# A change to a kernel

A Trainium2 kernel in raw Bass for eight cores. Each change is traced through the code before it is run; then its result is given, and at the end why.

## The inputs

From the reference program:

~~~python
D_MODEL = 1024
BATCH = 8
SEQ = 2048
DEPTH = 1
GRID_W = 64
CTX_LEN = 256
CONV_W = 512
CONV_K = 3
N_HEADS = 8
N_KV_HEADS = 2
HEAD_DIM = 64
ATT_W = N_HEADS * HEAD_DIM
KV_W = N_KV_HEADS * HEAD_DIM
WINDOW = 128
BLOCK = 128
ROPE_BASE = 10000.0
N_GROUPS = 4
EXPERTS_PER_GROUP = 8
N_EXPERTS = N_GROUPS * EXPERTS_PER_GROUP
TOP_K = 2
EXPERT_FF = 256
N_MOD = 6
NORM_EPS = 1e-6
NEG_INF = -1e30
IN_SIZES = (CONV_W, CONV_W, CONV_W, ATT_W, KV_W, KV_W, D_MODEL, D_MODEL)
IN_COLS = sum(IN_SIZES)
KV_OFF = 3 * CONV_W + ATT_W
kernel_name = 'hybrid_shortconv_swa_hmoe_dit_block'
def setup_inputs(seed: int = 0) -> dict:
    key = jax.random.key(seed)
    ks = jax.random.split(key, 24)
    f32 = jnp.float32
    D = D_MODEL
    def nrm(k, shape, scale):
        return jax.random.normal(k, shape, f32) * scale
    return {
        'x': nrm(ks[0], (BATCH, SEQ, D), 1.0),
        'c': nrm(ks[1], (BATCH, D), 1.0),
        'ctx': nrm(ks[2], (BATCH, CTX_LEN, D), 1.0),
        'c_ctx': nrm(ks[3], (D,), 1.0),
        'w_ada': nrm(ks[4], (DEPTH, D, N_MOD * D), 0.5 * D ** -0.5),
        'b_ada': nrm(ks[5], (DEPTH, N_MOD * D), 0.02),
        'norm1_g': 1.0 + nrm(ks[6], (DEPTH, D), 0.01),
        'w_in': nrm(ks[7], (DEPTH, D, IN_COLS), D ** -0.5),
        'w_conv': nrm(ks[8], (DEPTH, CONV_K, CONV_W), CONV_K ** -0.5),
        'b_conv': nrm(ks[9], (DEPTH, CONV_W), 0.02),
        'w_a': nrm(ks[10], (DEPTH, CONV_W, D), CONV_W ** -0.5),
        'w_b': nrm(ks[11], (DEPTH, ATT_W, D), ATT_W ** -0.5),
        'sink': nrm(ks[12], (DEPTH, N_HEADS), 0.5),
        'w_o': nrm(ks[13], (DEPTH, D, D), D ** -0.5),
        'norm2_g': 1.0 + nrm(ks[14], (DEPTH, D), 0.01),
        'w_group': nrm(ks[15], (DEPTH, D, N_GROUPS), D ** -0.5),
        'b_group': nrm(ks[16], (DEPTH, N_GROUPS), 0.01),
        'w_router': nrm(ks[17], (DEPTH, D, N_EXPERTS), D ** -0.5),
        'b_router': nrm(ks[18], (DEPTH, N_EXPERTS), 0.01),
        'w_up': nrm(ks[19], (DEPTH, N_EXPERTS, D, 2 * EXPERT_FF), D ** -0.5),
        'w_down': nrm(ks[20], (DEPTH, N_EXPERTS, EXPERT_FF, D), EXPERT_FF ** -0.5),
        'final_g': 1.0 + nrm(ks[21], (D,), 0.01),
    }
~~~

## The kernel

This version passes the check below. Parts that the changes do not touch are left out, as marked.

~~~python
import heapq
from contextlib import ExitStack
import numpy as np
import concourse.bass as bass
import concourse.bacc as bacc
import concourse.mybir as mybir
from concourse.bass_utils import run_bass_kernel_spmd
F32 = mybir.dt.float32
BF16 = mybir.dt.bfloat16
I32 = mybir.dt.int32
ALU = mybir.AluOpType
AF = mybir.ActivationFunctionType
AX = mybir.AxisListType
L = 2048
CTX = 256
D = 1024
NE = 32
BIG = 1.0e30
CAP = 256
NDYN = 15
NBLK = NE + NDYN
NRING = 6
OOBV = 1 << 20
NRC = 352
SBW = 53200
WINDOW = 300
class Sched:
    ENGS = ("pe", "act", "dve", "pool", "sp")
    def __init__(self, nc, stack):
        self.nc = nc
        self.stack = stack
        self.ops = []
        self.esem = {e: stack.enter_context(nc.semaphore("sem_" + e)) for e in self.ENGS}
        self.dsems = {}
        self.lw = np.full(SBW, -1, dtype=np.int64)
        self.lr = {e: np.full(SBW, -1, dtype=np.int64) for e in self.ENGS}
        self.dreads = []
        self.res = {}
        self.cache = {}
    def _dsem(self, key):
        if key not in self.dsems:
            self.dsems[key] = self.stack.enter_context(self.nc.semaphore("dsem_%d" % len(self.dsems)))
        return self.dsems[key]
    def _where(self, a):
# ... lines 45 to 61 left out
        return None, got
    def _cost(self, eng, outs, dma, cost, fast):
        if dma is not None:
            return (0.9 if eng == "pool" else 0.1), (cost or 0.0)
# ... lines 66 to 77 left out
        return 0.12 + n / 900.0, 0.0
    def op(self, eng, fn, reads=(), writes=(), dma=None, cost=None, fast=False):
        oid = len(self.ops)
        deps = set()
        rd, wr = [], []
        for a in reads:
            k, c = self._where(a)
            if k is not None and k[0] == "psum":
                wr.append((k, c))
            else:
                rd.append((k, c))
        for a in writes:
            wr.append(self._where(a))
        for k, c in rd:
            if k is None:
                deps.update(np.unique(self.lw[c]).tolist())
            else:
                st = self.res.get(k)
                if st is not None and st[0] is not None:
                    deps.add(st[0])
        for k, c in wr:
            if k is None:
                deps.update(np.unique(self.lw[c]).tolist())
                for e in self.ENGS:
                    deps.update(np.unique(self.lr[e][c]).tolist())
                lo, hi = c[0], c[-1]
                for o, oc in self.dreads:
                    if oc[0] <= hi and oc[-1] >= lo and o not in deps and np.isin(oc, c, assume_unique=True).any():
                        deps.add(o)
            else:
                st = self.res.get(k)
                if st is not None:
                    if st[0] is not None:
                        deps.add(st[0])
                    deps.update(st[1])
        deps.discard(-1)
        self.ops.append(dict(eng=eng, fn=fn, deps=deps, dma=dma, sig=False, cost=self._cost(eng, writes, dma, cost, fast)))
        for k, c in rd:
            if k is None:
                if dma is not None:
                    self.dreads.append((oid, c))
                else:
                    self.lr[eng][c] = oid
            else:
                self.res.setdefault(k, [None, []])[1].append(oid)
        for k, c in wr:
            if k is None:
                self.lw[c] = oid
            else:
                self.res[k] = [oid, []]
        return oid
# ... lines 129 to 146 left out
        def finish(i, end):
            o = ops[i]
            o["end"] = end
            for s_ in succ[i]:
                same = ops[s_]["eng"] == o["eng"] and o["dma"] is None
                at[s_] = max(at[s_], end + (0.02 if same else lat))
                left[s_] -= 1
                if left[s_] == 0:
                    heapq.heappush(ev, (at[s_], 0, s_))
        def rates(t):
            act_ = [r for r in rings if rings[r][0] and rings[r][0][0][2] <= t + 1e-9]
            if len(act_) == 2:
                return {r: rings[r][1] for r in act_}
            return {r: 1.0 for r in act_}
# ... lines 161 to 179 left out
        def next_dma(t):
            best = None
            rt = rates(t)
            for r in rings:
                q = rings[r][0]
                if q:
                    c = t + q[0][1] / rt[r] if r in rt else q[0][2]
                    best = c if best is None else min(best, c)
            return best
# ... lines 189 to 279 left out
        def semof(k):
            return self.esem[k[1]] if k[0] == "e" else self._dsem(k[1])
# ... lines 282 to 291 left out
                def body(eng, lst=lst, fin=fin):
                    for waits, o in lst:
                        for k, v in waits:
                            eng.wait_ge(semof(k), v)
                        ins = o["fn"](eng)
                        if o["tick"] is not None:
                            k, v = o["tick"]
                            ins.then_inc(semof(k), 16 if k[0] == "d" else 1)
                    for k, v in fin:
                        eng.wait_ge(semof(k), v)
                getattr(block, handles[e])(body)
def weave(main, side):
    tm = float(sum(c for c, _ in main)) or 1.0
    ts = float(sum(c for c, _ in side)) or 1.0
    done_m, done_s, j = 0.0, 0.0, 0
    for c, f in main:
        while j < len(side) and done_s / ts <= done_m / tm:
            side[j][1]()
            done_s += side[j][0]
            j += 1
        f()
        done_m += c
    while j < len(side):
        side[j][1]()
        j += 1
def build_program():
    nc = bacc.Bacc("TRN2", target_bir_lowering=False)
    def DIN(n, s):
        return nc.dram_tensor(n, list(s), F32, kind="ExternalInput").ap()
# ... lines 321 to 331 left out
    hd_d = nc.dram_tensor("hd", [L, D], BF16).ap()
    yd_d = nc.dram_tensor("yd", [2 * L, D], BF16).ap()
    out_d = nc.dram_tensor("out", [L, D], F32, kind="ExternalOutput").ap()
    with ExitStack() as st:
        sb = st.enter_context(nc.sbuf_tensor("sb", [128, SBW], F32))
        ps = [st.enter_context(nc.psum_tensor("ps%d" % i, [128, 512], F32)) for i in range(8)]
        S = Sched(nc, st)
        def view(off, n, dt=F32):
            assert off % 4 == 0
            if dt == BF16:
                return sb[:, off // 4:(off + 2 * n) // 4].bitcast(BF16)
            v = sb[:, off // 4:off // 4 + n]
            return v if dt == F32 else v.bitcast(dt)
        top = [0]
        def alloc(nbytes):
            o = top[0]
            top[0] += nbytes
            assert top[0] <= SBW * 4, top[0]
            return o
        def const(n, dt=F32):
            es = 2 if dt == BF16 else 4
            return view(alloc(n * es), n, dt)
# ... lines 354 to 359 left out
        toki = [const(2 * n_, I32).rearrange("p (s n) -> p s n", n=n_) for n_ in (NE, NDYN)]
        eidi = const(2 * NDYN, I32); dsm = const(16); rb = const(432, BF16)
        HT0 = alloc(36864)
        HT = [view(HT0 + c * 8192, 4096, BF16).rearrange("p (k n) -> p k n", n=512) for c in range(4)]
        HT.append(view(HT0 + 32768, 2048, BF16).rearrange("p (k n) -> p k n", n=256))
        QO0 = alloc(16384)
        QO = [view(QO0 + c * 4096, 2048, BF16).rearrange("p (j n) -> p j n", n=512) for c in range(4)]
        UC0 = alloc(16400)
        UC = view(UC0, 8200, BF16).rearrange("p (j n) -> p j n", n=2050)
# ... lines 369 to 397 left out
        def slot(i, n=512):
            return view(wbytes[i], 4096, BF16).rearrange("p (k n) -> p k n", n=n)
        def slotf(i):
            return view(wbytes[i], 4096, BF16)
# ... lines 402 to 415 left out
        HX = HT0 + 32768
# ... lines 417 to 420 left out
        def x1t(t):
            c, i = divmod(t, 4)
            if i < 2:
                return view(HT0 + c * 8192 + i * 4096, 1024).rearrange("p (a n) -> p a n", n=256)
            if i == 2:
                return view(QO0 + c * 4096, 1024).rearrange("p (a n) -> p a n", n=256)
            return UCf[:, :, c * 256:(c + 1) * 256]
        def q4(a):
            return a.rearrange("p (a n) -> p a n", n=256)
        def nbytes(a):
            n = 4
            for _, k_ in [tuple(d) for d in a.ap]:
                n *= k_
            return n
        def gdma(out, in_, key, reads=(), also=()):
            S.op("pool", lambda e: e.dma_start(out=out, in_=in_), reads=reads, writes=[out] + list(also), dma=key, cost=nbytes(out) / 340e3)
        def sdma(out, in_, key, reads=(), also=()):
            S.op("sp", lambda e: e.dma_start(out=out, in_=in_), reads=reads, writes=[out] + list(also), dma=key, cost=nbytes(out) / 300e3)
        def mm(out, lst, reads):
            def fn(e):
                ins = None
                for (o, l, r, s0, s1) in lst:
                    ins = e.matmul(o, lhsT=l, rhs=r, start=s0, stop=s1)
                return ins
            us = 0.0
            for (o, l, r, s0, s1) in lst:
                n = 1
                for _, k_ in [tuple(d) for d in o.ap][1:]:
                    n *= k_
                us += max(n, 128) * (4 if r.dtype == F32 else 1) / 2350.0
            S.op("pe", fn, reads=reads, writes=[out], cost=us)
        def act(out, in_, func, scale=1.0, extra=(), accum=None):
            w = [out] + ([accum] if accum is not None else [])
            if accum is None:
                S.op("act", lambda e: e.activation(out=out, in_=in_, func=func, scale=scale), reads=[in_] + list(extra), writes=w)
            else:
                S.op("act", lambda e: e.activation(out=out, in_=in_, func=func, accum_out=accum), reads=[in_], writes=w)
        def tt(out, a, b, op, eng="dve"):
            S.op(eng, lambda e: e.tensor_tensor(out=out, in0=a, in1=b, op=op), reads=[a, b], writes=[out])
        def ttb(out, a, b, op, rd):
            S.op("dve", lambda e: e.tensor_tensor(out=out, in0=a, in1=b, op=op), reads=rd, writes=[out])
        def ts(out, a, s1, s2, o0, o1=None, rd=(), eng="dve"):
            if o1 is None:
                S.op(eng, lambda e: e.tensor_scalar(out=out, in0=a, scalar1=s1, scalar2=None, op0=o0), reads=[a] + list(rd), writes=[out])
            else:
                S.op(eng, lambda e: e.tensor_scalar(out=out, in0=a, scalar1=s1, scalar2=s2, op0=o0, op1=o1), reads=[a] + list(rd), writes=[out])
        def stt(out, a, s, b, o0, o1, rd=(), eng="dve"):
            S.op(eng, lambda e: e.scalar_tensor_tensor(out=out, in0=a, scalar=s, in1=b, op0=o0, op1=o1), reads=[a, b] + list(rd), writes=[out])
        def cpy(out, a, eng="dve"):
            S.op(eng, lambda e: e.tensor_copy(out=out, in_=a), reads=[a], writes=[out], fast=a.dtype == BF16)
        def recip(out, a):
            S.op("dve", lambda e: e.reciprocal(out=out, in_=a), reads=[a], writes=[out])
        pools = {}
        def setpool(name, banks):
            pools[name] = [list(banks), 0]
        def bank(name):
            p = pools[name]
            b = p[0][p[1] % len(p[0])]
            p[1] += 1
            return ps[b]
# ... lines 481 to 485 left out
        def x_load(t):
            src = x_d[t * 128:(t + 1) * 128, :] if t < 16 else ctx_d[(t - 16) * 128:(t - 15) * 128, :]
            sdma(xs[t % 6], src, ("xs", t % 6), also=[("xl", t)])
# ... lines 489 to 502 left out
        def late_loads():
            gdma(C2, c2_d, "c_c2", [("xl", 5)]); gdma(S2, s2_d, "c_s2", [("xl", 5)])
        def late_loads2():
            gdma(slotf(6), wsl_d[2], ("w", 6), [("xl", 13)])
        def late_loads3():
            gdma(slotf(7), wsl_d[3], ("w", 7), [("xl", 17)])
            gdma(m01, m01_d, "c_m01", [("xl", 17)])
            gdma(wrt.rearrange("p k n -> p (k n)"), wrt_d, "c_wrt", [("xl", 17)])
            gdma(rb, rb_d, "c_rb", [("xl", 17)])
# ... lines 512 to 536 left out
        def n1_sq(t):
            act(junk, xs[t % 6], AF.Square, accum=ss[:, t:t + 1])
        def rs_a(rs, s_):
            ts(rs, s_, 1.0 / D, 1e-6, ALU.mult, ALU.add)
            act(rs, rs, AF.Sqrt)
# ... lines 542 to 551 left out
            def fn(e):
                ins = None
                for k in range(8):
                    ins = e.transpose(psb[:, k * 128:(k + 1) * 128], x2[:, k * 128:(k + 1) * 128], identb)
                return ins
            S.op("pe", fn, reads=[x2, identb], writes=[b_[:]], cost=0.6)
            return b_
        def n1_copy(t, b_):
            src = b_[:, :].bitcast(BF16).rearrange("p (k n) -> p k n", n=128)
            cc_, tc = (t // 4, t % 4) if t < 16 else (4, t - 16)
            dst = HT[cc_][:, :, tc * 128:(tc + 1) * 128]
            if t % 2 == 0:
                act(dst, src, AF.Copy)
            else:
                cpy(dst, src)
        def n1_step(t):
            def f():
                n1_sq(t)
                rs_a(rstd[:, t:t + 1], ss[:, t:t + 1])
                recip(rstd[:, t:t + 1], rstd[:, t:t + 1])
                n1_copy(t, n1_apply(t))
            return f
        def cx_step(c, j):
            def f():
                w_ = cxw[j // 2]; jj = j % 2
                bA = bank("main"); bB = bank("main")
                mm(bA[:], [(bA[:], w_[:, k, 2 * jj * 128:(2 * jj + 1) * 128], HT[c][:, k, :], k == 0, k == 7) for k in range(8)],
                   [w_[:, :, 2 * jj * 128:(2 * jj + 1) * 128], HT[c]])
                mm(bB[:], [(bB[:], w_[:, k, (2 * jj + 1) * 128:(2 * jj + 2) * 128], HT[c][:, k, :], k == 0, k == 7) for k in range(8)],
                   [w_[:, :, (2 * jj + 1) * 128:(2 * jj + 2) * 128], HT[c]])
                act(tmpA[j % 2], bA[:], AF.Copy)
                tt(UC[:, j, 1 + c * 512:1 + (c + 1) * 512], bB[:], tmpA[j % 2], ALU.mult)
            return f
        _ru = [0]
        def proj_step(w_, c, dst):
            def f():
                i = _ru[0] % 2
                _ru[0] += 1
                bA = bank("main")
                mm(bA[:], [(bA[:], w_[:, k, :], HT[c][:, k, :], k == 0, k == 7) for k in range(8)], [w_, HT[c]])
                act(qr[i], bA[:], AF.Copy)
                bB = bank("main")
                mm(bB[:], [(bB[:], pmb, qr[i], True, True)], [pmb, qr[i]])
                cs = slice(c * 512, (c + 1) * 512)
                tt(tmpA[i], bA[:], C2[:, cs], ALU.mult)
                tt(tmpB[i], bB[:], S2[:, cs], ALU.mult)
                tt(dst, tmpA[i], tmpB[i], ALU.add)
            return f
        def v_step(tiles):
            def f():
                bV = bank("main")
                lst = []
                for i, t in enumerate(tiles):
                    h_ = HT[t // 4]; o = (t % 4) * 128
                    for k in range(8):
                        lst.append((bV[:, i * 128:(i + 1) * 128], h_[:, k, o:o + 128], kvw[:, k, 128:256], k == 0, k == 7))
                mm(bV[:], lst, [HT[tiles[0] // 4], kvw[:, :, 128:256]])
                n = len(tiles)
                src = bV[:, 0:n * 128].rearrange("p (t v d) -> p t v d", v=2, d=64)
                dst = Vx[:, tiles[0]:tiles[0] + n, :].rearrange("p t (v d) -> p t v d", d=65)[:, :, :, 0:64]
                act(dst, src, AF.Copy)
            return f
        for t in range(4):
            n1_step(t)()
        late_loads()
        for pc in (0, 2049):
            v_ = UC[:, :, pc:pc + 1]
            S.op("dve", lambda e, v_=v_: e.memset(v_, 0.0), writes=[v_])
        for c in range(4):
            main = [(3.4, cx_step(c, j)) for j in range(4)]
# ... lines 622 to 629 left out
        mm(bK[:], [(bK[:, 0:256], kvw[:, k, 0:128], HT[4][:, k, :], k == 0, k == 7) for k in range(8)], [kvw[:, :, 0:128], HT[4]])
        act(kT[:, 2048:2304], bK[:, 0:256], AF.Copy)
        v_step([16, 17])()
        wsb = [wsx[0], wsx[1], view(P0 + 2048, 4096, BF16)]
        def mod2_load(n):
            i = n % 2 if n < 6 else 2
            gdma(wsb[i], wad_d[4 + n], ("wsx", i))
        act(esb, esb, AF.Exp)
        gdma(slotf(0), wab_d[0], ("w", 0), [("xl", 17)]); gdma(slotf(1), wab_d[1], ("w", 1), [("xl", 17)])
        gdma(slotf(2), wsl_d[4], ("w", 2), [("xl", 17)]); gdma(slotf(3), wsl_d[6], ("w", 3), [("xl", 17)])
        gdma(slotf(4), wsl_d[5], ("w", 4), [("xl", 17)]); gdma(slotf(5), wsl_d[7], ("w", 5), [("xl", 17)])
        def mod2_step(n):
            def f():
                mod2_load(n)
                w2 = wsb[n % 2 if n < 6 else 2]
                w_ = w2.rearrange("p (k n) -> p k n", n=512)
                b_ = bank("misc")
                lst = []
                for j in range(4):
                    for k in range(8):
                        lst.append((b_[:, j:j + 1], w_[:, k, j * 128:(j + 1) * 128], scb1[:, k:k + 1], k == 0, k == 7))
                mm(b_[:], lst, [w2, scb1])
                tt(mod2T[:, n * 4:(n + 1) * 4], b_[:, 0:4], b2T[:, n * 4:(n + 1) * 4], ALU.add)
            return f
        def expand(vecT, dst, scale=1.0):
            for h in range(2):
                b_ = bank("misc")
                mm(b_[:], [(b_[:, j * 128:(j + 1) * 128], vecT[:, h * 4 + j:h * 4 + j + 1].to_broadcast([128, 128]), identf, True, True)
                           for j in range(4)], [vecT, identf])
                act(dst[:, h * 512:(h + 1) * 512], b_[:], AF.Copy, scale=scale)
        def mod2_finish():
            stt(a2T, mod2T[:, 16:24], 1.0, ng2T, ALU.add, ALU.mult)
            expand(mod2T[:, 0:8], G1, scale=0.5)
        def n2_vectors():
            expand(a2T, A2b)
            expand(mod2T[:, 8:16], B2b)
# ... lines 666 to 672 left out
            def f():
                i = _cv[0] % 2
                _cv[0] += 1
                t_ = cvt[i]
                o0 = c * 512
                ts(t_, UC[:, j, o0:o0 + 512], wcs[:, j * 3:j * 3 + 1], bcs[:, j:j + 1], ALU.mult, ALU.add, rd=[wcs, bcs])
                stt(t_, UC[:, j, o0 + 1:o0 + 513], wcs[:, j * 3 + 1:j * 3 + 2], t_, ALU.mult, ALU.add, rd=[wcs])
                stt(t_, UC[:, j, o0 + 2:o0 + 514], wcs[:, j * 3 + 2:j * 3 + 3], t_, ALU.mult, ALU.add, rd=[wcs])
                b_ = bank("main")
                mm(b_[:], [(b_[:], bw[:, k, j * 128:(j + 1) * 128], HT[c][:, k, :], k == 0, k == 7) for k in range(8)],
                   [bw[:, :, j * 128:(j + 1) * 128], HT[c]])
                tt(UC[:, j, o0:o0 + 512], b_[:], t_, ALU.mult)
# ... lines 685 to 700 left out
        def sc_step(u, i):
            def f():
# ... lines 703 to 708 left out
                p_ = Pbs[u["pb"]][:, i, :]
                act(p_, b_[:], AF.Exp, scale=0.125)
                if mk is not None:
                    p4 = p_.rearrange("p (b n) -> p b n", n=128)
                    m_ = m01[:, mk * 128:(mk + 1) * 128]
                    S.op("pool", lambda e: e.tensor_tensor(out=p4, in0=p4, in1=m_.unsqueeze(1).to_broadcast([128, 4, 128]), op=ALU.mult),
                         reads=[p_, m_], writes=[p_])
            return f
        def pv_step(u):
            def f():
# ... lines 719 to 732 left out
                ot = otm[u["n"] % 2].rearrange("p (j v d) -> p j v d", v=2, d=64)[:, :, kvh, :]
                S.op("dve", lambda e: e.tensor_tensor(out=ot, in0=O4[:, :, 0:64], in1=d_[:, 4:8].unsqueeze(2).to_broadcast([128, 4, 64]), op=ALU.mult),
                     reads=[b_[:], d_[:, 4:8]], writes=[ot])
            return f
        def tr_step(n):
            def f():
                ot = otm[n % 2]
                b_ = bank("misc")
                psb = b_[:, :].bitcast(BF16)
                S.op("pe", lambda e: [e.transpose(psb[:, j * 128:(j + 1) * 128], ot[:, j * 128:(j + 1) * 128], identb) for j in range(4)][-1],
                     reads=[ot, identb], writes=[b_[:]], cost=0.3)
                act(QO[n // 4][:, :, (n % 4) * 128:(n % 4 + 1) * 128], psb[:, 0:512].rearrange("p (j n) -> p j n", n=128), AF.Copy)
            return f
        def att_steps(cs):
            out = []
            for u in [u for c in cs for u in att_units(c)]:
                out += [(0.62, sc_step(u, k)) for k in range(len(u["kts"]))]
                out.append((0.3, pv_step(u)))
                if u["kvh"] == 1:
                    out.append((0.3, tr_step(u["n"])))
            return out
# ... lines 754 to 762 left out
        def fold_step(q):
            def f():
                h, k2 = divmod(q, 4)
                s_ = wst[q % 2]
                sdma(s_, wo_d[h, :, k2 * 1024:(k2 + 1) * 1024], ("wst", q % 2))
                g_ = G1[:, h * 512:(h + 1) * 512]
                ttb(wov[h][:, 2 * k2:2 * k2 + 2, :], s_.rearrange("p (k n) -> p k n", n=512), g_.unsqueeze(1).to_broadcast([128, 2, 512]), ALU.mult, [s_, g_])
            return f
# ... lines 771 to 773 left out
        def gate_step(c, oc):
            def f():
                os_ = slice(oc * 128, (oc + 1) * 128); gs = slice((oc % 4) * 128, (oc % 4 + 1) * 128)
                tv = []
                for (g_, w_, src) in ((ga[oc // 4], wav, UC[:, :, c * 512:(c + 1) * 512]), (gb[oc // 4], wbv, QO[c])):
# ... lines 779 to 782 left out
                    _ta[0] += 1
                    act(t_, bG[:], AF.Tanh, scale=0.5)
                    stt(t_, t_, 1.0, bY[:], ALU.add, ALU.mult)
                    tv.append(t_)
                tt(mT[c % 2][:, oc, :], tv[0], tv[1], ALU.add)
            return f
        def x1_load(c):
            for t in range(4 * c, 4 * c + 4):
                sdma(x1t(t), x_d[t * 128:(t + 1) * 128, :].rearrange("p (a n) -> p a n", n=256), ("x1", t), also=[("x1", t)])
        def wo_step(t):
            def f():
                c, i = divmod(t, 4)
                for h in range(2):
                    b_ = bank("main")
                    m_ = mT[c % 2][:, :, i * 128:(i + 1) * 128]
                    mm(b_[:], [(b_[:], m_[:, k, :], wov[h][:, k, :], k == 0, k == 7) for k in range(8)], [m_, wov[h]])
                    xv = x1t(t)[:, 2 * h:2 * h + 2, :]
                    tt(xv, xv, q4(b_[:]), ALU.add)
                act(q4(junkw), x1t(t), AF.Square, accum=ss2[:, t:t + 1])
            return f
        def rstd2_step(t0, n):
            def f():
                r_ = rstd2[:, t0:t0 + n]
                rs_a(r_, ss2[:, t0:t0 + n])
                recip(r_, r_)
            return f
        def xhb(t):
            return xh[t % 4] if t >= 12 else xh[t % 2]
        def n2_apply(t):
            def f():
                xb = xhb(t)
                stt(q4(t1f), x1t(t), rstd2[:, t:t + 1], q4(A2b), ALU.mult, ALU.mult, rd=[rstd2[:, t:t + 1]])
                tt(xb, t1f, B2b, ALU.add)
                S.op("sp", lambda e: e.dma_start(out=hd_d[t * 128:(t + 1) * 128, :], in_=xb), reads=[xb], writes=[("hd", t)], dma=("hd", t % 4), cost=0.9)
            return f
        def n2_tr(t):
            def f():
                b_ = bank("misc")
                psb = b_[:, :].bitcast(BF16)
                x2 = xhb(t)
                def fn(e):
                    ins = None
                    for k in range(8):
                        ins = e.transpose(psb[:, k * 128:(k + 1) * 128], x2[:, k * 128:(k + 1) * 128], identb)
                    return ins
                S.op("pe", fn, reads=[x2, identb], writes=[b_[:]], cost=0.6)
                act(hTt[t % 2], psb.rearrange("p (k n) -> p k n", n=128), AF.Copy)
            return f
        def n2_route(t):
            def f():
                b_ = bank("misc")
                mm(b_[:], [(b_[:, 0:36], hTt[t % 2][:, k, :], wrt[:, k, :], k == 0, k == 7) for k in range(8)], [hTt[t % 2], wrt])
                tt(lg[:, t, :], b_[:, 0:36], brtb, ALU.add)
            return f
        def n2_steps(c):
            ts_ = list(range(4 * c, 4 * c + 4))
            out = [(0.5, rstd2_step(4 * c, 4))]
            for i in range(6):
                if i < 4:
                    out.append((2.0, n2_apply(ts_[i])))
                if 1 <= i <= 4:
                    out.append((1.0, n2_tr(ts_[i - 1])))
                if i >= 2:
                    out.append((0.5, n2_route(ts_[i - 2])))
            return out
# ... lines 848 to 854 left out
        NI = len(items)
# ... lines 856 to 858 left out
        wuv = [r[:, 0:4096].rearrange("p (k n) -> p k n", n=512) for r in ring]
        wdv = [r[:, 4096:6144].rearrange("p (f n) -> p f n", n=1024) for r in ring]
        def W(i, after=()):
            kind, n = items[i]
            r_ = ring[i % NRING]
            if kind == "s":
                gdma(r_, wex_d[n], ("wr", i % NRING), after)
            else:
                def fn(e):
                    v = e.value_load(eidi[0:1, n:n + 1], min_val=0, max_val=NE - 1)
                    c = e.value_load(eidi[0:1, NDYN + n:NDYN + n + 1], min_val=0, max_val=1)
                    return e.dma_start(out=r_, in_=wex_d[bass.ds(v, 1)].rearrange("a p n -> (a p) n"), cond=c > 0)
                S.op("pool", fn, reads=[eidi], writes=[r_], dma=("wr", i % NRING), cost=0.05)
        i32r = rc[:, 0:32]; thr7 = rc[:, 32:39]; acst = rc[:, 39:41]; tcst = rc[:, 41:57]
        one32 = rc[:, 89:121]; i15 = rc[:, 121:136]
# ... lines 874 to 876 left out
        r_M = view(R0 + 2048, 512, BF16).rearrange("p (t n) -> p t n", n=32)
        gsh = view(R0 + 3072, 64).rearrange("p (t n) -> p t n", n=4)
        sm = view(R0 + 3328, 160).rearrange("p (a t) -> p a t", t=16)
        rk = view(R0 + 3968, 32).rearrange("p (k t) -> p k t", t=16)
# ... lines 881 to 884 left out
        _oh = [0]
        def red(out, a, op, cost=0.6):
            S.op("dve", lambda e: e.tensor_reduce(out=out, in_=a, axis=AX.X, op=op), reads=[a], writes=[out], cost=cost)
        def argmax_onehot(src, tmp, oh_, m_, x_, nt, ncol):
            bc = lambda a: a.unsqueeze(2).to_broadcast([128, nt, ncol])
            io = i32r[:, 0:ncol].unsqueeze(1).to_broadcast([128, nt, ncol])
            red(m_, src, ALU.max, 0.25)
            ttb(tmp, src, bc(m_), ALU.is_equal, [src, m_])
            S.op("dve", lambda e: e.scalar_tensor_tensor(out=tmp, in0=tmp, scalar=-64.0, in1=io, op0=ALU.mult, op1=ALU.add), reads=[tmp, i32r], writes=[tmp])
            red(x_, tmp, ALU.min, 0.25)
            ttb(oh_, tmp, bc(x_), ALU.is_equal, [tmp, x_])
        def route_steps(c):
            tl = slice(4 * c, 4 * c + 4)
            smc = lambda a: sm[:, a, tl]
            def pick():
                lgg = lg[:, tl, 0:4]; lge = lg[:, tl, 4:36]
                ml = tm32[0]; tmp = tm32[1]
                argmax_onehot(lgg, gtm[:, 0], gtm[:, 1], smc(0), smc(1), 4, 4)
                ttb(gsh[:, tl, :], lgg, smc(0).unsqueeze(2).to_broadcast([128, 4, 4]), ALU.subtract, [lgg, smc(0)])
                ts(gtm[:, 1], gtm[:, 1], BIG, -BIG, ALU.mult, ALU.add)
                ttb(ml.rearrange("p t (g n) -> p t g n", n=8), lge.rearrange("p t (g n) -> p t g n", n=8),
                    gtm[:, 1].unsqueeze(3).to_broadcast([128, 4, 4, 8]), ALU.add, [lge, gtm[:, 1]])
                argmax_onehot(ml, tmp, Kh[0][:, tl, :], smc(2), smc(3), 4, 32)
                stt(ml, Kh[0][:, tl, :], -BIG, ml, ALU.mult, ALU.add)
                argmax_onehot(ml, tmp, Kh[1][:, tl, :], smc(4), smc(5), 4, 32)
                tt(r_M[:, tl, :], Kh[0][:, tl, :], Kh[1][:, tl, :], ALU.add)
            def rank():
                bR = bank("main")
                o4 = bR[:, 0:128].rearrange("p (t n) -> p t n", n=32)
                lst = [(o4, ustr, r_M[:, tl, :], True, False)]
                for t in range(4 * c):
                    lst.append((o4, ones1, r_M[:, t:t + 1, :].to_broadcast([128, 4, 32]), False, False))
                for t in range(3):
                    lst.append((o4[:, t + 1:4, :], ones1, r_M[:, 4 * c + t:4 * c + t + 1, :].to_broadcast([128, 3 - t, 32]), False, t == 2))
                mm(bR[:], lst, [rb, ones1, r_M[:, 0:4 * c + 4, :]])
                for k in range(2):
                    tmp = tm32[1 + k]
                    ttb(tmp, o4, Kh[k][:, tl, :], ALU.mult, [bR[:], Kh[k][:, tl, :]])
                    red(rk[:, k, tl], tmp, ALU.add, 0.25)
                    ob = OBs[c % 2]
                    ts(ob[:, :, k, 0:32], Kh[k][:, tl, :], acst[:, k:k + 1], None, ALU.mult, rd=[acst])
                    ttb(ob[:, :, k, 32:64], Kh[k][:, tl, :], tcst[:, tl].unsqueeze(2).to_broadcast([128, 4, 32]), ALU.mult, [Kh[k][:, tl, :], tcst])
            def table():
                for t in range(4):
                    for k in range(2):
                        o_ = oh[_oh[0] % 6]
                        _oh[0] += 1
                        ob = OBs[c % 2][:, t, k, :]
                        r_ = rk[:, k, 4 * c + t:4 * c + t + 1]
                        S.op("dve", lambda e, o_=o_, r_=r_: e.tensor_scalar(out=o_, in0=i256, scalar1=r_, scalar2=None, op0=ALU.is_equal),
                             reads=[rb, r_], writes=[o_], cost=0.22)
                        first = c == 0 and t == 0 and k == 0
                        last = c == 3 and t == 3 and k == 1
                        mm(tbank[:], [(tbank[0:64, 0:256], ob, o_, first, last)], [o_, ob])
            return [(4.0, pick), (2.0, rank), (2.5, table)]
        gs_ = lambda c: [(5.1, gate_step(c, oc)) for oc in range(8)]
        weave(gs_(0), att_steps((2,)))
        x1_load(0)
        weave(gs_(1), att_steps((3,)) + [(1.0, fold_step(q)) for q in range(8)])
        x1_load(1)
        setpool("main", range(5))
        tbank = ps[5]
        for t in range(0, 4):
            wo_step(t)()
        weave(gs_(2), [(2.5, mod2_step(6)), (2.5, mod2_step(7))] + n2_steps(0) + [(3.4, wo_step(t)) for t in range(4, 8)] + route_steps(0) + n2_steps(1))
        x1_load(2)
        for t in range(8, 12):
            wo_step(t)()
        weave(gs_(3), n2_steps(2) + route_steps(1) + route_steps(2))
        x1_load(3)
        for i in range(4):
            W(i, [("x1", 15)])
        for t in range(12, 17):
            if t < 16:
                wo_step(t)()
                rstd2_step(t, 1)()
                n2_apply(t)()
            if t > 12:
                n2_tr(t - 1)()
                n2_route(t - 1)()
        for s_ in route_steps(3):
            s_[1]()
        W(4, [("hd", 15)]); W(5, [("hd", 15)])
        XG0 = CS0
        OB0 = CS0 + 16384
        YL0 = M0 + 8192
        X0 = Z1 + 10880
        def slot_rows(tbk, n, ro, to, o):
            tb = view(o, 256)[0:2 * n, :]
            ab = view(o + 1024, 128).rearrange("p (s n) -> p s n", n=64)
            e0 = view(o + 1536, 2 * n).rearrange("p (s n) -> p s n", n=n)
            cpy(tb, tbk[0:2 * n, 0:256])
            S.op("pe", lambda e: [e.transpose(tbk[:, 256 + s_ * 64:256 + s_ * 64 + 2 * n], tb[:, s_ * 128:(s_ + 1) * 128], identf[0:2 * n, 0:2 * n]) for s_ in range(2)][-1],
                 reads=[tb, identf], writes=[tbk[:]], cost=0.5)
            ab2 = ab[:, :, 0:2 * n]
            cpy(ab2, tbk[:, 256:384].rearrange("p (s n) -> p s n", n=64)[:, :, 0:2 * n])
            a1 = ab[:, :, 0:n]; a2 = ab[:, :, n:2 * n]
            ts(e0, a2, 0.0, float(OOBV), ALU.is_equal, ALU.mult)
            stt(a1, a2, 256.0, a1, ALU.mult, ALU.add)
            stt(ro, a1, -256.0, e0, ALU.add, ALU.add)
            ts(to, ro, 1, None, ALU.logical_shift_right)
        slot_rows(tbank, NE, rowi[0], toki[0], X0)
        G2b = view(X0 + 11264, 1024, BF16)
        bG2 = ps[7]
        for h in range(2):
            mm(bG2[:], [(bG2[:, j * 128:(j + 1) * 128], mod2T[:, 24 + h * 4 + j:25 + h * 4 + j].to_broadcast([128, 128]), identf, True, True) for j in range(4)],
               [mod2T, identf])
            act(G2b[:, h * 512:(h + 1) * 512], bG2[:], AF.Copy)
        def gates():
            act(gsh, gsh, AF.Exp)
            g_ = sm[:, 6, :]; d_ = sm[:, 7, :]; s_ = sm[:, 8, :]
            red(g_, gsh, ALU.add, 0.25)
            recip(g_, g_)
            tt(d_, sm[:, 4, :], sm[:, 2, :], ALU.subtract)
            act(d_, d_, AF.Exp)
            ts(s_, d_, 1.0, None, ALU.add)
            recip(s_, s_)
            tt(g12[:, 0, :], s_, g_, ALU.mult)
            tt(g12[:, 1, :], g12[:, 0, :], d_, ALU.mult)
            gf = g12.rearrange("p k t -> p (k t)")
            gbf = view(OV0, 32, BF16); gr = view(OV0 + 64, 32)
            cpy(gbf, gf); cpy(gp[:, 0, :], gbf)
            tt(gr, gf, gp[:, 0, :], ALU.subtract)
            cpy(gbf, gr); cpy(gp[:, 1, :], gbf)
            tt(gp[:, 2, :], gr, gp[:, 1, :], ALU.subtract)
        OV0 = OB0 + 8192
        gates()
        ovt = view(OV0, 96).rearrange("p (a n) -> p a n", n=32)
        rki = view(OV0 + 384, 96, I32).rearrange("p (a n) -> p a n", n=32)
        rkf = view(OV0 + 768, 64).rearrange("p (a n) -> p a n", n=32)
        blk = view(OV0 + 1024, 32)
        eidf = view(OV0 + 1152, NDYN)
        big = view(OV0 + 1280, 512)
        ov7 = big[:, 0:224].rearrange("p (e j) -> p e j", j=7)
        cm15 = big[:, 0:480].rearrange("p (j e) -> p j e", e=32)
        b3 = big.rearrange("p (t n) -> p t n", n=32)
        OB15 = view(Z1 + 4224, 480, BF16).rearrange("p (i n) -> p i n", n=NDYN)
        OBV15 = view(Z1 + 5184, 960, BF16).rearrange("p (i n) -> p i n", n=2 * NDYN)
        bO = ps[7]
        def over_a():
            mm(bO[:], [(bO[:, 0:32], ones1, r_M[:, t, :], t == 0, t == 15) for t in range(16)], [ones1, r_M])
            ttb(ov7, bO[:, 0:32].unsqueeze(2).to_broadcast([128, 32, 7]), thr7.unsqueeze(1).to_broadcast([128, 32, 7]), ALU.is_gt, [bO[:], thr7])
            red(ovt[:, 0, :], ov7, ALU.add)
            S.op("dve", lambda e: e.tensor_tensor_scan(out=ovt[:, 1, :], data0=one32, data1=ovt[:, 0, :], initial=0.0, op0=ALU.mult, op1=ALU.add),
                 reads=[one32, ovt[:, 0, :]], writes=[ovt[:, 1, :]])
            tt(ovt[:, 2, :], ovt[:, 1, :], ovt[:, 0, :], ALU.subtract)
            ttb(cm15, ovt[:, 1, :].unsqueeze(1).to_broadcast([128, NDYN, 32]), i15.unsqueeze(2).to_broadcast([128, NDYN, 32]), ALU.is_le, [ovt[:, 1, :], i15])
            red(eidf, cm15, ALU.add)
            ts(eidi[0:1, 0:NDYN], eidf[0:1, :], float(NE - 1), None, ALU.min)
            ts(eidi[0:1, NDYN:2 * NDYN], eidf[0:1, :], float(NE) - 0.5, None, ALU.is_lt)
        def over_b():
            rf = rk.rearrange("p k t -> p (k t)")
            cpy(rki[:, 0, :], rf)
            ts(rki[:, 1, :], rki[:, 0, :], 8, None, ALU.logical_shift_right)
            ts(rki[:, 2, :], rki[:, 0, :], 255, None, ALU.bitwise_and)
            cpy(rkf, rki[:, 1:3, :])
            for k in range(2):
                ttb(b3, Kh[k], ovt[:, 2, :].unsqueeze(1).to_broadcast([128, 16, 32]), ALU.mult, [Kh[k], ovt[:, 2, :]])
                red(blk[:, k * 16:(k + 1) * 16], b3, ALU.add)
            tt(blk, blk, rkf[:, 0, :], ALU.add)
            stt(blk, rkf[:, 0, :], 0.5, blk, ALU.is_gt, ALU.mult)
            ts(blk, blk, -1.0, None, ALU.add)
            ttb(OB15, i15.unsqueeze(1).to_broadcast([128, 32, NDYN]), blk.unsqueeze(2).to_broadcast([128, 32, NDYN]), ALU.is_equal, [i15, blk])
            for k in range(2):
                ks = slice(k * 16, (k + 1) * 16)
                ts(OBV15[:, ks, 0:NDYN], OB15[:, ks, :], acst[:, k:k + 1], None, ALU.mult, rd=[acst])
                ttb(OBV15[:, ks, NDYN:2 * NDYN], OB15[:, ks, :], tcst.unsqueeze(2).to_broadcast([128, 16, NDYN]), ALU.mult, [OB15[:, ks, :], tcst])
        def over_c(q):
            def f():
                for i in range(8 * q, 8 * q + 8):
                    o_ = oh[_oh[0] % 6]
                    _oh[0] += 1
                    r_ = rkf[:, 1, i:i + 1]
                    S.op("dve", lambda e, o_=o_, r_=r_: e.tensor_scalar(out=o_, in0=i256, scalar1=r_, scalar2=None, op0=ALU.is_equal),
                         reads=[rb, r_], writes=[o_], cost=0.22)
                    mm(bO[:], [(bO[0:2 * NDYN, 0:256], OBV15[:, i, :], o_, i == 0, i == 31)], [o_, OBV15[:, i, :]])
            return f
        over_at = {0: [over_a], 1: [over_b]}
        for q in range(4):
            over_at[2 + q // 2] = over_at.get(2 + q // 2, []) + [over_c(q)]
        over_at[3].append(lambda: slot_rows(bO, NDYN, rowi[1], toki[1], OV0 + 1280))
        XG = [view(XG0 + i * 2048, 1024, BF16) for i in range(8)]
        xg_all = view(XG0, 8192, BF16)
        S.op("pool", lambda e: e.memset(xg_all, 0.0), writes=[xg_all])
        YB = [view(OB0 + i * 2048, 1024, BF16) for i in range(4)] + [view(YL0 + i * 2048, 1024, BF16) for i in range(4)]
        FGt = view(Z1 + 4096, 1024)
        XT = [view(X0 + i * 4096, 2048, BF16).rearrange("p (k n) -> p k n", n=256) for i in range(2)]
        acT = [view(X0 + 8192 + i * 1024, 512, BF16).rearrange("p (f n) -> p f n", n=256) for i in range(2)]
        sab = [view(X0 + 10240 + i * 512, 256, BF16) for i in range(2)]
        junk2 = [view(Z1 + i * 2048, 1024, BF16) for i in range(2)]
        hdk = [("hd", t) for t in range(16)]
        def G(i):
            for s in range(2):
                x_ = XG[(i % 4) * 2 + s]
                kd, n = items[i]
                ix = toki[0 if kd == "s" else 1][:, s, n:n + 1]
                S.op("pool", lambda e, x_=x_, ix=ix: e.indirect_dma_start(
                    out=x_, out_offset=None, in_=hd_d, in_offset=bass.IndirectOffsetOnAxis(ap=ix, axis=0), bounds_check=L - 1, oob_is_err=False),
                    reads=hdk + [ix], writes=[x_], dma=("XG", i % 4, s), cost=0.8 if items[i][0] == "s" else 0.05)
        def T(i):
            for s in range(2):
                x_ = XG[(i % 4) * 2 + s]
                psb = ps[s][:, :].bitcast(BF16)
                def fn(e, x_=x_, psb=psb):
                    ins = None
                    for k in range(8):
                        ins = e.transpose(psb[:, k * 128:(k + 1) * 128], x_[:, k * 128:(k + 1) * 128], identb)
                    return ins
                S.op("pe", fn, reads=[x_, identb], writes=[ps[s][:]], cost=0.5)
                cpy(XT[i % 2][:, :, s * 128:(s + 1) * 128], psb.rearrange("p (k n) -> p k n", n=128))
        def U(i):
            r = i % NRING
            for j in range(2):
                b = ps[2 + j]
                lst = []
                for a_ in range(2):
                    for k in range(8):
                        lst.append((b[:, a_ * 256:(a_ + 1) * 256], wuv[r][:, k, a_ * 256 + j * 128:a_ * 256 + (j + 1) * 128], XT[i % 2][:, k, :], k == 0, k == 7))
                mm(b[:], lst, [wuv[r], XT[i % 2]])
                act(sab[j], b[:, 0:256], AF.Silu)
                tt(acT[i % 2][:, j, :], b[:, 256:512], sab[j], ALU.mult)
        def F(i):
            r = i % NRING
            S.op("dve", lambda e: e.tensor_tensor(out=wdv[r], in0=wdv[r], in1=G2b.unsqueeze(1).to_broadcast([128, 2, 1024]), op=ALU.mult),
                 reads=[wdv[r], G2b], writes=[wdv[r]], cost=1.2)
        def Dn(i):
            r = i % NRING
            for s in range(2):
                yb = YB[(i % 4) * 2 + s]
                for h in range(2):
                    b = ps[4 + (i * 4 + s * 2 + h) % 3]
                    a_ = acT[i % 2][:, :, s * 128:(s + 1) * 128]
                    w_ = wdv[r][:, :, h * 512:(h + 1) * 512]
                    mm(b[:], [(b[:], a_[:, f, :], w_[:, f, :], f == 0, f == 1) for f in range(2)], [a_, w_])
                    act(yb[:, h * 512:(h + 1) * 512], b[:], AF.Copy)
        def O(i):
            for s in range(2):
                q = (i % 4) * 2 + s
                kd, n = items[i]
                ix = rowi[0 if kd == "s" else 1][:, s, n:n + 1]
                S.op("pool", lambda e, q=q, ix=ix: e.indirect_dma_start(
                    out=yd_d, out_offset=bass.IndirectOffsetOnAxis(ap=ix, axis=0),
                    in_=YB[q], in_offset=None, bounds_check=2 * L - 1, oob_is_err=False),
                    reads=[YB[q], ix], writes=[("yd", i, s)], dma=("YB", q), cost=0.8 if items[i][0] == "s" else 0.05)
        for i in range(4):
            G(i)
        T(0)
        for i in range(NI + 1):
            if i < NI:
                U(i)
            if i + 1 < NI:
                T(i + 1)
            if i < NI:
                F(i)
            for f_ in over_at.get(i, []):
                f_()
            if i >= 1:
                Dn(i - 1)
                O(i - 1)
            if i == 0:
                G(4)
            if i == 12:
                sdma(FGt, fg_d.partition_broadcast(128), 'c_fg')
            if i + 5 < NI:
                G(i + 5)
            if i >= 1 and i - 1 + NRING < NI:
                W(i - 1 + NRING)
        NYT = 8
        YT = [view(W1 + i * 4096, 2048, BF16).rearrange("p (k n) -> p k n", n=1024) for i in range(NYT)]
        ydk = [("yd", i, s) for i in range(NI) for s in range(2)]
        def yload(t):
            y_ = YT[t % NYT]
            S.op("sp", lambda e: e.dma_start(out=y_, in_=yd_d[t * 256:(t + 1) * 256, :].rearrange("(p k) n -> p k n", k=2)),
                 reads=ydk, writes=[y_], dma=("YT", t % NYT), cost=1.7)
        for t in range(NYT):
            yload(t)
        dgs = [view(o, 768, BF16).rearrange("p (k a n) -> p k a n", k=2, n=128) for o in (OV0, OV0 + 1536, HX, HX + 1536)]
        setpool("main", range(8))
        def diag_step(t):
            for k_ in range(2):
                for a_ in range(3):
                    g_ = gp[:, a_, k_ * 16 + t:k_ * 16 + t + 1]
                    act(dgs[t % 4][:, k_, a_, :], identb, AF.Copy, scale=g_, extra=[g_])
        def sum_step(t):
            dg = dgs[t % 4]; y_ = YT[t % NYT]
            for h in range(2):
                b_ = bank("main")
                mm(b_[:], [(b_[:], dg[:, k_, a_, :], y_[:, k_, h * 512:(h + 1) * 512], k_ + a_ == 0, k_ + a_ == 3) for k_ in range(2) for a_ in range(3)], [dg, y_])
                xv = x1t(t)[:, 2 * h:2 * h + 2, :]
                tt(xv, xv, q4(b_[:]), ALU.add)
            if t + NYT < 16:
                yload(t + NYT)
            act(q4(junk2[t % 2]), x1t(t), AF.Square, accum=ss3[:, t:t + 1])
        def out_step(t0, t1):
            r_ = rstd3[:, t0:t1]
            rs_a(r_, ss3[:, t0:t1])
            recip(r_, r_)
            for u in range(t0, t1):
                xu = x1t(u)
                stt(xu, xu, rstd3[:, u:u + 1], q4(FGt), ALU.mult, ALU.mult, rd=[rstd3[:, u:u + 1]])
                S.op("sp", lambda e, u=u, xu=xu: e.dma_start(out=out_d[u * 128:(u + 1) * 128, :].rearrange("p (a n) -> p a n", n=256), in_=xu),
                     reads=[xu], writes=[("out", u)], dma=("out", u % 4), cost=1.7)
        for t in range(4):
            diag_step(t)
# ... lines 1189 to 1200 left out
def _host_consts():
# ... lines 1202 to 1205 left out
    col = (tok % 64).astype(np.float32)
    ang = np.concatenate([row[:, None] * inv_freq[None, :], col[:, None] * inv_freq[None, :]], axis=1).astype(np.float32)
    cos = np.cos(ang).astype(np.float32); sin = np.sin(ang).astype(np.float32)
    p = np.arange(128)
# ... lines 1210 to 1215 left out
    m_next = (j <= i).astype(np.float32)
    m01 = np.concatenate([m_prev, m_next], axis=1)
    m_ = np.arange(128)
    swm = (m_ // 64) * 64 + ((m_ % 64) + 32) % 64
# ... lines 1220 to 1222 left out
def _kslot(w, nk):
    n = w.shape[1]
    return np.ascontiguousarray(w.reshape(nk, 128, n).transpose(1, 0, 2).reshape(128, nk * n))
def _in_slots(w):
    b0, cg0, xin0, q0, k0, ga0, gb0 = 0, 512, 1024, 1536, 2048, 2304, 3328
    r = lambda o, n: list(range(o, o + n))
    cx = []
    for j in range(4):
        cx += r(cg0 + j * 128, 128) + r(xin0 + j * 128, 128)
    q = []
    for j in range(4):
        q += r(q0 + j * 64, 64) + r(q0 + (4 + j) * 64, 64)
    sets = [cx[:512], cx[512:], q, r(b0, 512), r(ga0, 512), r(ga0 + 512, 512), r(gb0, 512), r(gb0 + 512, 512)]
    return np.stack([_kslot(w[:, s], 8) for s in sets]), _kslot(w[:, r(k0, 256)], 8)
def _expert_rows(wu, wd):
    a = wu.reshape(NE, 8, 128, 512).transpose(0, 2, 1, 3).reshape(NE, 128, 4096)
    b = wd.reshape(NE, 2, 128, D).transpose(0, 2, 1, 3).reshape(NE, 128, 2048)
    return np.ascontiguousarray(np.concatenate([a, b], axis=2))
def _route_consts():
    rc = np.zeros((128, NRC), dtype=np.float32)
# ... lines 1243 to 1256 left out
_NC_CACHE = {}
def kernel(x, c, ctx, c_ctx, w_ada, b_ada, norm1_g, w_in, w_conv, b_conv, w_a, w_b, sink, w_o,
# ... lines 1259 to 1268 left out
    w_b0 = f(w_b)[0]
    wb_rows = np.concatenate([w_b0[o:o + 64] for j in range(4) for o in (j * 64, (4 + j) * 64)], axis=0)
    w_o0 = f(w_o)[0]
    rc, rb = _route_consts()
    shared = dict(
# ... lines 1274 to 1282 left out
        sinkp=f(sink)[0],
        wrt=_kslot(np.concatenate([f(w_group)[0], f(w_router)[0]], axis=1), 8),
        brt=np.ascontiguousarray(np.concatenate([f(b_group)[0], f(b_router)[0]], axis=0)),
        wex=_expert_rows(f(w_up)[0], f(w_down)[0]), rc=rc, rb=rb,
        c2=c2, s2=s2, ident=ident, m01=m01, pm=pm,
# ... lines 1288 to 1290 left out
    for b in range(8):
        m = dict(shared)
        m["x"] = x[b]
        m["ctx"] = ctx[b]
        m["cc"] = np.ascontiguousarray(np.concatenate([c[b].reshape(8, 128).T, cct], axis=1))
        in_maps.append(m)
    res = run_bass_kernel_spmd(nc, in_maps, core_ids=list(range(8)))
    return np.stack([np.asarray(res.results[b]["out"], dtype=np.float32) for b in range(8)], axis=0)
~~~

## The check

Each version is built for the chip and then run in the instruction-level simulator with its race detector on. The run must end, and the outputs must be finite and agree with the reference within bounds. A version can fail by a data race, a semaphore race, a deadlock, NaN or inf, wrong values, a read of memory that it has not written, or a refusal by the build. The simulator fills memory that was never written with NaN and refuses most reads of bytes that still belong to an earlier tile.

## Change 1, to the kernel above

~~~diff
--- before.py
+++ after.py
@@ -953,7 +953,7 @@
         weave(gs_(3), n2_steps(2) + route_steps(1) + route_steps(2))
         x1_load(3)
         for i in range(4):
-            W(i, [("x1", 15)])
+            W(i, [("x1", 12), ("x1", 13), ("x1", 14), ("x1", 15)])
         for t in range(12, 17):
             if t < 16:
                 wo_step(t)()
@@ -964,7 +964,7 @@
                 n2_route(t - 1)()
         for s_ in route_steps(3):
             s_[1]()
-        W(4, [("hd", 15)]); W(5, [("hd", 15)])
+        W(4, [("hd", 15)])
         XG0 = CS0
         OB0 = CS0 + 16384
         YL0 = M0 + 8192
@@ -991,7 +991,7 @@
                [mod2T, identf])
             act(G2b[:, h * 512:(h + 1) * 512], bG2[:], AF.Copy)
         def gates():
-            act(gsh, gsh, AF.Exp)
+            S.op("act", lambda e: e.activation(out=gsh, in_=gsh, func=AF.Exp), reads=[gsh, toki[0]], writes=[gsh])
             g_ = sm[:, 6, :]; d_ = sm[:, 7, :]; s_ = sm[:, 8, :]
             red(g_, gsh, ALU.add, 0.25)
             recip(g_, g_)
@@ -1024,7 +1024,7 @@
         def over_a():
             mm(bO[:], [(bO[:, 0:32], ones1, r_M[:, t, :], t == 0, t == 15) for t in range(16)], [ones1, r_M])
             ttb(ov7, bO[:, 0:32].unsqueeze(2).to_broadcast([128, 32, 7]), thr7.unsqueeze(1).to_broadcast([128, 32, 7]), ALU.is_gt, [bO[:], thr7])
-            red(ovt[:, 0, :], ov7, ALU.add)
+            S.op("dve", lambda e: e.tensor_reduce(out=ovt[:, 0, :], in_=ov7, axis=AX.X, op=ALU.add), reads=[ov7, toki[0]], writes=[ovt[:, 0, :]], cost=0.6)
             S.op("dve", lambda e: e.tensor_tensor_scan(out=ovt[:, 1, :], data0=one32, data1=ovt[:, 0, :], initial=0.0, op0=ALU.mult, op1=ALU.add),
                  reads=[one32, ovt[:, 0, :]], writes=[ovt[:, 1, :]])
             tt(ovt[:, 2, :], ovt[:, 1, :], ovt[:, 0, :], ALU.subtract)
@@ -1034,7 +1034,7 @@
             ts(eidi[0:1, NDYN:2 * NDYN], eidf[0:1, :], float(NE) - 0.5, None, ALU.is_lt)
         def over_b():
             rf = rk.rearrange("p k t -> p (k t)")
-            cpy(rki[:, 0, :], rf)
+            S.op("dve", lambda e: e.tensor_copy(out=rki[:, 0, :], in_=rf), reads=[rf, toki[0]], writes=[rki[:, 0, :]])
             ts(rki[:, 1, :], rki[:, 0, :], 8, None, ALU.logical_shift_right)
             ts(rki[:, 2, :], rki[:, 0, :], 255, None, ALU.bitwise_and)
             cpy(rkf, rki[:, 1:3, :])
@@ -1064,8 +1064,9 @@
             over_at[2 + q // 2] = over_at.get(2 + q // 2, []) + [over_c(q)]
         over_at[3].append(lambda: slot_rows(bO, NDYN, rowi[1], toki[1], OV0 + 1280))
         XG = [view(XG0 + i * 2048, 1024, BF16) for i in range(8)]
-        xg_all = view(XG0, 8192, BF16)
-        S.op("pool", lambda e: e.memset(xg_all, 0.0), writes=[xg_all])
+        for i in range(8):
+            xz = view(XG0 + i * 2048, 512)
+            S.op("dve" if i < 2 else "pool", lambda e, xz=xz: e.memset(xz, 0.0), writes=[xz])
         YB = [view(OB0 + i * 2048, 1024, BF16) for i in range(4)] + [view(YL0 + i * 2048, 1024, BF16) for i in range(4)]
         FGt = view(Z1 + 4096, 1024)
         XT = [view(X0 + i * 4096, 2048, BF16).rearrange("p (k n) -> p k n", n=256) for i in range(2)]
@@ -1106,7 +1107,7 @@
         def F(i):
             r = i % NRING
             S.op("dve", lambda e: e.tensor_tensor(out=wdv[r], in0=wdv[r], in1=G2b.unsqueeze(1).to_broadcast([128, 2, 1024]), op=ALU.mult),
-                 reads=[wdv[r], G2b], writes=[wdv[r]], cost=1.2)
+                 reads=[wdv[r], G2b, toki[0]], writes=[wdv[r]], cost=1.2)
         def Dn(i):
             r = i % NRING
             for s in range(2):
@@ -1126,8 +1127,11 @@
                     out=yd_d, out_offset=bass.IndirectOffsetOnAxis(ap=ix, axis=0),
                     in_=YB[q], in_offset=None, bounds_check=2 * L - 1, oob_is_err=False),
                     reads=[YB[q], ix], writes=[("yd", i, s)], dma=("YB", q), cost=0.8 if items[i][0] == "s" else 0.05)
-        for i in range(4):
-            G(i)
+        G(0)
+        G(1)
+        W(5, [toki[0]])
+        G(2)
+        G(3)
         T(0)
         for i in range(NI + 1):
             if i < NI:
~~~

### Trace

1. Diff, in order.
   - `W(0..3)`: the `after` list grows from `("x1", 15)` to `("x1", 12)` through `("x1", 15)`. It touches ring slots 0-3 and dma keys ("wr", 0..3).
   - `W(5, [("hd", 15)])` is removed here; `W(4, ...)` stays.
   - `gates`: the Exp on `gsh` is written out as an `S.op` with `toki[0]` as an extra read.
   - `over_a`: the `red` into `ovt[:, 0, :]` is written out, with `toki[0]` added.
   - `over_b`: the copy into `rki[:, 0, :]` is written out, with `toki[0]` added.
   - XG clearing: one pool memset becomes eight, two on dve and six on pool.
   - `F`: `toki[0]` is added to the reads.
   - `W(5, [toki[0]])` now stands between `G(1)` and `G(2)`.

2. W(0..3). `x1_load(3)` runs `sdma(..., ("x1", t), also=[("x1", t)])` for t = 12, 13, 14, 15, so each resource has a writer before the loop. In `op`, `deps.add(st[0])` adds that writer's id for each of the four. Could the three new dependencies close a cycle? Every id in `deps` comes from an op already appended, so edges point backwards only. The x1 loads wait on earlier readers of UC, HT and QO, never on a W recorded after them. Each key ("x1", t) is used by one DMA, so its full count is 16 and no other increment can meet the wait. This closes.

3. W(4) and the missing W(5). Who fills ring slot 5 before its first reader? `U(5)` uses `wuv[5]` at i = 5, `F(5)` follows it, and `Dn(5)` comes at i = 6. The new `W(5, [toki[0]])` is recorded before `T(0)`, hence before all three. It writes all of `r_`, and `self.lw[c] = oid` makes U(5) depend on it. The next user of key ("wr", 5) is W(11), called when i - 1 + 6 = 11, so i = 6. At that trip `Dn(5)` precedes W(11), which therefore picks up U(5), F(5) and Dn(5) as readers or writers of the same words. W(11) follows W(5)'s completion through them, so the two increments of that semaphore are never in flight together.

4. Does anything depend on W(5) being early? Dropping `("hd", 15)` removes an ordering against the last row store. W(5) reads `wex_d`, an input, and writes `ring[5]`; it touches no `hd_d` bytes. Old contents of the ring[5] words may still have readers. Those are found by `self.lr` for engines and by `self.dreads` for DMA readers, over exact words, whichever named dependency is present. Could an op between the old and new places write bytes of ring[5]? In the earlier order such a write would have destroyed expert 5's weights. In the new order it would come before the load, which rewrites the whole slot. Conversely, a temporary read after the new point would have to lie inside live weights in both versions. The move exposes no new overlap. `items` is built in lines left out; either branch of W is safe to evaluate only if the kind is "s", since `eidi` is written later, in `over_a`. The old call stood before `over_a` too and passed `after`, which only the "s" branch uses. The item list itself is untouched.

5. Reads of `toki[0]`. Its writer is `ts(to, ro, 1, None, ALU.logical_shift_right)` inside `slot_rows(tbank, NE, rowi[0], toki[0], X0)`. `gates()`, over_a, over_b, F and W(5) are all recorded after that call. The write covers [128, 2, 32], the full view, so every added read has a writer. Is toki[0] rewritten afterwards? The second `slot_rows` writes `toki[1]`, a separate `const`. W(5) stores its toki[0] read in `dreads` with no later writer, which only adds bookkeeping. None of the extra reads becomes an instruction operand, so engine and dtype rules are unaffected.

6. Written-out instructions against the helpers they replace.
   - Exp: `act` used `scale=1.0`; the new call leaves scale out, as the helper's own accumulate branch does. The operand remains `gsh`, fp32 in place.
   - Reduce: same `axis=AX.X`, same add, and cost 0.6, the `red` default. The output is fp32 in `ovt`.
   - Copy: `rf` is an fp32 view and `rki` is I32. `cpy` set fast only for BF16, so False is unchanged. The integer conversion is still on dve.
   Could a lambda see a rebound name? `gsh` and `ovt` are not reassigned in the printed lines, and `rf` is local to `over_b`. This closes.

7. XG clearing, bytes. The old view was 8192 BF16 = 16384 B from XG0. The new ones are `view(XG0 + i * 2048, 512)` in fp32: i = 0 covers 0-2047, i = 3 covers 6144-8191, i = 7 covers 14336-16383. The union is the same 16384 B and ends where OB0 = CS0 + 16384 begins. Zero has the same bits in fp32 and bf16. `xz=xz` binds each view, so late binding of the loop variable does no harm. Memset of fp32 SBUF is a legal operation on both engines.

8. XG clearing, order. G(0) writes `XG[0]` and `XG[1]`, now cleared by dve, from the pool queue. Is that cross-engine write-after-write ordered? G's `writes=[x_]` collects `self.lw[c]`, the dve memset, so a dependency exists and a wait on dve's semaphore follows. This matters because a gather may skip out-of-bounds rows and leave the zeros. G(1) depends on the pool memsets of XG[2] and XG[3], G(2) on 4 and 5, G(3) on 6 and 7. The Trainium skill says the eight Q7 cores are not a barrier for each other, so pool program order alone is insufficient; the deps list contains those memsets. Their lowering into waits lies in `emit`, left out, and keeps the one pool memset to gather relation of before. The dve memsets also inherit earlier readers and writers of the CS0 words through `lw`, `lr` and `dreads`.

9. Uninitialised data at T. T(0) reads XG[0] and XG[1], T(3) reads 6 and 7: all cleared or gathered. T(4) reuses slots 0 and 1 after G(4), recorded at i = 0 after T(0), and skipped rows keep earlier finite rows. G(4) at i = 0 and G(5) at i = 0 (i + 5) are as before. Nothing reads an uncleared byte.

10. F with `toki[0]`. F(0) multiplies `wdv[0]` by G2b on dve and now also awaits a dve result recorded much earlier. Dve produced toki[0] before anything that needs F, so no cycle is possible. Pool's side: W(5) waits for toki[0], as G(0) already does.

11. Queue order after reordering. `order` is left out; the printed `finish` releases an op only when its `left` count reaches zero, over the recorded acyclic deps. Added edges restrict it and two removed edges (old `hd`, the single memset) are not data edges for the new ops.

12. Weighing. No fault was found. The riskiest new access is the dve memset of XG[0] and XG[1] ahead of a pool-issued gather; `deps.update(np.unique(self.lw[c]).tolist())` on the gather's write closes it. Next is the later W(5), closed by its being recorded before U(5) and by the word-exact tracking. The forecast is a clean run with unchanged values.

Verdict before the run: it passes the check (chance of passing: 94 in 100).

### Result

The version passed the check. It also gave the right result on a Trainium2 chip.

## Why change 1 passed

A near version produced NaN or inf:

~~~text
NonfiniteError: ps1 has 240 nan elements, 0.18310546875%
~~~

From that version to this one:

~~~diff
--- before.py
+++ after.py
@@ -992,5 +992,5 @@
             act(G2b[:, h * 512:(h + 1) * 512], bG2[:], AF.Copy)
         def gates():
-            act(gsh, gsh, AF.Exp)
+            S.op("act", lambda e: e.activation(out=gsh, in_=gsh, func=AF.Exp), reads=[gsh, toki[0]], writes=[gsh])
             g_ = sm[:, 6, :]; d_ = sm[:, 7, :]; s_ = sm[:, 8, :]
             red(g_, gsh, ALU.add, 0.25)
@@ -1025,5 +1025,5 @@
             mm(bO[:], [(bO[:, 0:32], ones1, r_M[:, t, :], t == 0, t == 15) for t in range(16)], [ones1, r_M])
             ttb(ov7, bO[:, 0:32].unsqueeze(2).to_broadcast([128, 32, 7]), thr7.unsqueeze(1).to_broadcast([128, 32, 7]), ALU.is_gt, [bO[:], thr7])
-            red(ovt[:, 0, :], ov7, ALU.add)
+            S.op("dve", lambda e: e.tensor_reduce(out=ovt[:, 0, :], in_=ov7, axis=AX.X, op=ALU.add), reads=[ov7, toki[0]], writes=[ovt[:, 0, :]], cost=0.6)
             S.op("dve", lambda e: e.tensor_tensor_scan(out=ovt[:, 1, :], data0=one32, data1=ovt[:, 0, :], initial=0.0, op0=ALU.mult, op1=ALU.add),
                  reads=[one32, ovt[:, 0, :]], writes=[ovt[:, 1, :]])
@@ -1035,5 +1035,5 @@
         def over_b():
             rf = rk.rearrange("p k t -> p (k t)")
-            cpy(rki[:, 0, :], rf)
+            S.op("dve", lambda e: e.tensor_copy(out=rki[:, 0, :], in_=rf), reads=[rf, toki[0]], writes=[rki[:, 0, :]])
             ts(rki[:, 1, :], rki[:, 0, :], 8, None, ALU.logical_shift_right)
             ts(rki[:, 2, :], rki[:, 0, :], 255, None, ALU.bitwise_and)
@@ -1065,4 +1065,7 @@
         over_at[3].append(lambda: slot_rows(bO, NDYN, rowi[1], toki[1], OV0 + 1280))
         XG = [view(XG0 + i * 2048, 1024, BF16) for i in range(8)]
+        for i in range(8):
+            xz = view(XG0 + i * 2048, 512)
+            S.op("dve" if i < 2 else "pool", lambda e, xz=xz: e.memset(xz, 0.0), writes=[xz])
         YB = [view(OB0 + i * 2048, 1024, BF16) for i in range(4)] + [view(YL0 + i * 2048, 1024, BF16) for i in range(4)]
         FGt = view(Z1 + 4096, 1024)
@@ -1105,5 +1108,5 @@
             r = i % NRING
             S.op("dve", lambda e: e.tensor_tensor(out=wdv[r], in0=wdv[r], in1=G2b.unsqueeze(1).to_broadcast([128, 2, 1024]), op=ALU.mult),
-                 reads=[wdv[r], G2b], writes=[wdv[r]], cost=1.2)
+                 reads=[wdv[r], G2b, toki[0]], writes=[wdv[r]], cost=1.2)
         def Dn(i):
             r = i % NRING
~~~

The easiest place to break is the clearing of the gather buffers. `G` uses `bounds_check=L - 1, oob_is_err=False`. For an empty slot `slot_rows` adds `OOBV` (1048576) to `ro`, and half of that still exceeds 2047, so the row is skipped and its bytes in `XG` stay. `T` then transposes the whole buffer, half s = 1 into `ps[1]`.

The eight memsets cover 8 × 2048 = 16384 B, exactly the eight buffers. G's `writes=[x_]` orders each gather after its memset through `deps.update(np.unique(self.lw[c]).tolist())`, across dve and pool alike. The rule comes from the code; the message shows its breach.

The near version lacks the memset loop. The message names ps1, and 240 is 0.18310546875% of 131072 = 128 × 1024, the bank seen as bf16, as `T` writes it. One wholly NaN row would give 1024, so 240 likely comes from leftover fp32 bytes read as bf16, not from memory never written. The message does not name the tile. Empty slots transpose into their own columns and `O` skips their rows, so harm to the chip's output looks unlikely (not run). The `toki[0]` reads only add orderings.

The trace in hindsight. The forecast was right. Steps 7 to 9 decided it: equal bytes (16384), each gather ordered after its memset through `lw`, and skipped rows left finite before `T`. Step 8 rested on the left-out `emit`, step 11 on `order`, step 4 on the left-out `items`. The pass settles for this build that the waits were emitted and that the late W(5) reaches slot 5 before `U(5)`. Step 9 says what the clearing is for but does not say that leftover bytes, as well as unwritten ones, can be NaN when read as bf16.

To carry over. When the clearing of a buffer filled by a gather that skips out-of-bounds rows is split or moved, add up the cleared bytes against the whole buffer and check that each gather depends on its own memset, since a full-tile transpose also reads the skipped rows.
